# A change to a kernel

A Trainium2 kernel in Tile for eight cores. Each change is traced through the code before it is run; then its result is given, and at the end why.

## The inputs

From the reference program:

~~~python
D_MODEL = 1024
BATCH = 1
SEQ = 1024
DEPTH = 1
NSA_HEADS = 8
NSA_KV_GROUPS = 2
NSA_HEAD_DIM = 64
NSA_REP = NSA_HEADS // NSA_KV_GROUPS
N_BRANCH = 3
CMP_BLOCK = 32
CMP_STRIDE = 16
CMP_HIDDEN = 256
SLC_BLOCK = 64
SLC_TOPK = 16
WINDOW = 512
Q_BLOCK = 128
RET_HEADS = 4
RET_HEAD_DIM = 128
RET_CHUNK = 128
ROPE_BASE = 10000.0
NSA_WIDTH = NSA_HEADS * NSA_HEAD_DIM
NSA_KV_WIDTH = NSA_KV_GROUPS * NSA_HEAD_DIM
RET_WIDTH = RET_HEADS * RET_HEAD_DIM
MIX_WIDTH = NSA_WIDTH + RET_WIDTH
SPLIT_SIZES = (NSA_WIDTH, 2 * N_BRANCH * NSA_KV_WIDTH, NSA_HEADS * N_BRANCH, 3 * RET_WIDTH, RET_WIDTH)
IN_WIDTH = NSA_WIDTH + 2 * N_BRANCH * NSA_KV_WIDTH + NSA_HEADS * N_BRANCH + 3 * RET_WIDTH + RET_WIDTH
D_FF = 2816
PLE_DIM = 256
N_LN = 4
ALPHA = (2.0 * DEPTH) ** 0.25
BETA = (8.0 * DEPTH) ** -0.25
LN_EPS = 1e-5
NEG = -1e30
kernel_name = "hybrid_nsa_retention_macaron_deepnorm"
_drawn_inputs = setup_float32
def setup_float32(seed: int = 0) -> dict:
    key = jax.random.key(0)
    ks = jax.random.split(key, 16)
    f32 = jnp.float32
    nrm = lambda k, shape, s: jax.random.normal(k, shape, f32) * s
    return {
        "x": nrm(ks[0], (BATCH, SEQ, D_MODEL), 1.0),
        "p": nrm(ks[1], (DEPTH, BATCH, SEQ, PLE_DIM), 1.0),
        "ffn_w13": nrm(ks[2], (DEPTH, 2, D_MODEL, 2 * D_FF), D_MODEL ** -0.5),
        "ffn_w2": nrm(ks[3], (DEPTH, 2, D_FF, D_MODEL), BETA * D_FF ** -0.5),
        "w_in": nrm(ks[4], (DEPTH, D_MODEL, IN_WIDTH), D_MODEL ** -0.5),
        "cmp_pos": nrm(ks[5], (DEPTH, 2, CMP_BLOCK, NSA_HEAD_DIM), 0.1),
        "cmp_w1": nrm(ks[6], (DEPTH, 2, CMP_BLOCK * NSA_HEAD_DIM, CMP_HIDDEN), (CMP_BLOCK * NSA_HEAD_DIM) ** -0.5),
        "cmp_w2": nrm(ks[7], (DEPTH, 2, CMP_HIDDEN, NSA_HEAD_DIM), CMP_HIDDEN ** -0.5),
        "ret_gn_g": 1.0 + nrm(ks[8], (DEPTH, RET_WIDTH), 0.02),
        "ret_gn_b": nrm(ks[9], (DEPTH, RET_WIDTH), 0.02),
        "w_out": nrm(ks[10], (DEPTH, MIX_WIDTH, D_MODEL), BETA * MIX_WIDTH ** -0.5),
        "w_ple": nrm(ks[11], (DEPTH, PLE_DIM, D_MODEL), BETA * PLE_DIM ** -0.5),
        "w_ple_gate": nrm(ks[12], (DEPTH, D_MODEL, D_MODEL), D_MODEL ** -0.5),
        "ln_g": 1.0 + nrm(ks[13], (DEPTH, N_LN, D_MODEL), 0.02),
        "ln_b": nrm(ks[14], (DEPTH, N_LN, D_MODEL), 0.02),
    }
def setup_float32(seed=0):
    import zlib
    import numpy as np
    out = dict(_drawn_inputs(seed))
    spreads = {}
    factors = {'cmp_pos': 6.196, 'ret_gn_g': 8.0, 'ret_gn_b': 8.0}
    for name, (base, spread) in spreads.items():
        noise = np.random.default_rng([zlib.crc32(name.encode()), seed]).standard_normal(out[name].shape)
        drawn = base * np.exp(spread * noise) if base else spread * noise
        out[name] = __import__('jax').numpy.asarray(drawn.astype(out[name].dtype))
    for name, factor in factors.items():
        out[name] = (out[name] * factor).astype(out[name].dtype)
    return out
def setup_inputs():
    return {k: jnp.asarray(v).astype(jnp.bfloat16) for k, v in setup_float32(0).items()}
~~~

## The kernel

This version passes the check below. Parts that the changes do not touch are left out, as marked.

~~~python
import ml_dtypes
# ... lines 2 to 7 stand in the diff
ALU = mybir.AluOpType
AX = mybir.AxisListType
ALL = ("core_a", "core_b", "hbm")
NEG = -1e30
ALPHA = 2.0 ** 0.25
EPS = 1e-5
DFF = 2816
C_KT, C_RAW, C_V, C_ST, C_END = 0, 256, 512, 772, 1284
def input_shard_spec():
    return {"x": (None, ALL, None), "p": (None, None, ALL, None)}
def _tables():
    f = np.float32
    i = np.arange(128, dtype=np.float64)
    gamma = 1.0 - np.exp2(-5.0 - np.arange(4, dtype=np.float64))
    freqs = (10000.0 ** (-np.arange(0, 128, 2, dtype=np.float32) / 128)).astype(f)
    tab = np.zeros((8, 128, 276), f)
    cm = np.zeros((8, 128, 4, 63), f)
    pad = np.zeros((8, 1, 2, 4, 128), f)
    for n in range(8):
        pos = (128 * n + np.arange(128)).astype(f)
        ang = pos[:, None] * freqs[None, :]
        sc = 128.0 ** -0.5
        tab[n, :, 0:64] = np.cos(ang)
        tab[n, :, 64:128] = np.sin(ang)
        tab[n, :, 128:192] = np.cos(ang) * sc
        tab[n, :, 192:256] = np.sin(ang) * sc
        gch = gamma ** 128
        tab[n, :, 256:260] = gamma[None, :] ** (127 - i[:, None]) * gch[None, :] ** (-n)
        tab[n, :, 260:264] = gamma[None, :] ** (i[:, None] + 1) * gch[None, :] ** (n - 1)
        tab[n, 65:73, 264] = np.where(np.arange(8) >= n, NEG, 0.0)
        tab[n, :, 265:273] = (np.arange(8) < n).astype(f)[None, :]
        last = np.arange(63) * 16 + 31
        cm[n] = np.where(last[None, :] <= pos[:, None], 0.0, NEG)[:, None, :]
        for b in range(4):
            if n - 4 + b < 0:
                pad[n, :, :, b, :] = 1.0
    dec = np.where(i[None, :, None] - i[:, None, None] >= 0, 1.0, 0.0)
    dec = np.stack([np.where(i[None, :] >= i[:, None], g ** (i[None, :] - i[:, None]), 0.0) for g in gamma], 1)
# ... lines 46 to 52 stand in the diff
    b = ml_dtypes.bfloat16
    return (tab, dec.astype(f).reshape(128, 512), stat.astype(b), cm.reshape(8, 128, 252).astype(b),
            ind.reshape(8, 2048).astype(b), pad.reshape(8, 1, 1024).astype(b))
def kernel(tc, ins, outs):
    nc = tc.nc
    groups = [list(range(8))]
    tab_np, dec_np, stat_np, cm_np, ind_np, pad_np = _tables()
    d_tab = nc.inline_tensor(tab_np, name="c_tab")
    d_dec = nc.inline_tensor(dec_np, name="c_dec")
    d_stat = nc.inline_tensor(stat_np, name="c_stat")
    d_cm = nc.inline_tensor(cm_np, name="c_cm")
    d_ind = nc.inline_tensor(ind_np, name="c_ind")
    d_pad = nc.inline_tensor(pad_np, name="c_pad")
    x, p, out = ins["x"], ins["p"], outs[0]
    V, S, G, T = nc.vector, nc.scalar, nc.gpsimd, nc.tensor
    with tc.sbuf_pool(name="const", bufs=1) as cp, tc.sbuf_pool(name="wts", bufs=8) as wp, \
            tc.sbuf_pool(name="act", bufs=1) as ap, tc.sbuf_pool(name="rot", bufs=2) as rp:
        pid = nc.sync.partition_id()
# ... lines 71 to 83 stand in the diff
            nc.sync.dma_start(out=v, in_=src)
# ... lines 85 to 102 stand in the diff
                T.transpose(pt[:, k, :], src[:, k * 128:(k + 1) * 128], ident)
            h = (n + 1) // 2
# ... lines 105 to 152 stand in the diff
        lnb = cp.tile([128, 4096], BF, name="lnb")
        gng = cp.tile([128, 512], BF, name="gng")
        gnb = cp.tile([128, 512], BF, name="gnb")
        tab = cp.tile([128, 276], F32, name="tab")
        dec = cp.tile([128, 512], F32, name="dec")
        cm4 = cp.tile([128, 252], BF, name="cm4")
        w2c = cp.tile([128, 2, 2, 64], BF, name="w2c")
        posr = cp.tile([32, 128], BF, name="posr")
        posT = cp.tile([128, 32], BF, name="posT")
        pbias = cp.tile([128, 4], F32, name="pbias")
        G.dma_start(out=tab[:], in_=d_tab[bass.ds(gpid, 1), :, :].rearrange("o p c -> (o p) c"))
        G.dma_start(out=cm4[:], in_=d_cm[bass.ds(gpid, 1), :, :].rearrange("o p c -> (o p) c"))
        G.dma_start(out=dec[:], in_=d_dec[:, :])
# ... lines 166 to 171 stand in the diff
        G.dma_start(out=gnb[:], in_=ins["ret_gn_b"][0].partition_broadcast(128))
        mine = ap.tile([128, C_END], BF, name="mine")
        recv = ap.tile([128, 12, C_END], BF, name="recv")
        G.memset(recv[:, 0:4, :], 0.0)
        kslc = ap.tile([128, 2, 1024], BF, name="kslc")
        kwin = ap.tile([128, 2, 512], BF, name="kwin")
        vwin = ap.tile([128, 4, 130], BF, name="vwin")
        kown = ap.tile([128, 4, 128], BF, name="kown")
        kcmp = ap.tile([128, 2, 63], BF, name="kcmp")
        vcmp = ap.tile([63, 2, 65], BF, name="vcmp")
        qs = ap.tile([128, 8, 128], BF, name="qs")
# ... lines 183 to 196 stand in the diff
            class PA:
                def tile(self, shape, dt, name, tag):
                    return psA.tile(shape, dt, name=name, tag=tag, bufs={"mm": 4, "y": 1, "tp": 2}[tag])
# ... lines 200 to 210 stand in the diff
                pp = ps.tile([128, 512], F32, name="pp", tag="mm")
                for k in range(8):
                    T.matmul(pp[:, 0:n], lhsT=x1T[:, k, :], rhs=w[:, k, :], start=(k == 0), stop=(k == 7))
                return pp
            pkv = proj(512, 512)
            kvn = ap.tile([128, 512], BF, name="kvn")
            S.copy(kvn[:], pkv[:])
            pt = ps.tile([128, 8, 128], BF, name="tpp", tag="tp")
            for a in range(4):
                src = kvn[:, a * 64:(a + 1) * 64].unsqueeze(1).to_broadcast([128, 2, 64])
                dup = rp.tile([128, 2, 64], BF, name="dup")
                V.tensor_copy(dup[:], src)
                T.transpose(pt[:, a, :], dup[:].rearrange("p a b -> p (a b)"), ident)
            raw = mine[:, C_RAW:C_V].rearrange("p (a j) -> p a j", a=4)
            pe = pt[:, 0:4, :].rearrange("p a (j s) -> p a j s", s=2)
            V.tensor_copy(raw[0:64], pe[0:64, :, :, 0])
            S.copy(raw[64:128], pe[64:128, :, :, 1])
            vv = mine[:, C_V:C_ST].rearrange("p (b g d) -> p b g d", b=2, g=2)
# ... lines 229 to 231 left out
            S.copy(kwn[:], pwin[:, 0:128])
            V.tensor_copy(vv[:, 1, :, 0:64], pwin[:, 128:256].rearrange("p (g d) -> p g d", g=2))
            gate = ap.tile([128, 24], F32, name="gate")
            S.activation(gate[:], pwin[:, 256:280], ACT.Tanh, scale=0.5)
            V.tensor_scalar(gate[:], gate[:], 0.5, 0.5, ALU.mult, ALU.add)
            pt = ps.tile([128, 8, 128], BF, name="tpp", tag="tp")
            for g in range(2):
                T.transpose(pt[0:64, g, :], kvn[:, 256 + g * 64:320 + g * 64], ident)
                T.transpose(pt[64:128, 2 + g, :], kwn[:, g * 64:g * 64 + 64], ident)
            V.tensor_copy(mine[0:64, 0:256].rearrange("p (a b) -> p a b", a=2), pt[0:64, 0:2, :])
            V.tensor_copy(mine[64:128, 0:256].rearrange("p (a b) -> p a b", a=2), pt[64:128, 2:4, :])
            S.copy(kown[0:64, 0:2, :], pt[0:64, 0:2, :])
            S.copy(kown[0:64, 2:4, :], pt[64:128, 2:4, :])
            def rotate(pp, co, dst):
                xs = pp[:].rearrange("p (h t d) -> p h t d", h=4, t=2)
                cos = tab[:, co:co + 64].unsqueeze(1).to_broadcast([128, 4, 64])
                sin = tab[:, co + 64:co + 128].unsqueeze(1).to_broadcast([128, 4, 64])
                t1 = rp.tile([128, 4, 2, 64], F32, name="rt1")
                t2 = rp.tile([128, 4, 2, 64], F32, name="rt2")
# ... lines 251 to 257 left out
            def scale_heads(dst, src, c):
                V.tensor_tensor(dst[:].rearrange("p (h d) -> p h d", h=4), src[:].rearrange("p (h d) -> p h d", h=4),
                                tab[:, c:c + 4].unsqueeze(2).to_broadcast([128, 4, 128]), ALU.mult)
# ... lines 261 to 265 left out
            S.copy(vr[:], proj(2328, 512)[:])
            pst = ps.tile([128, 512], F32, name="pst", tag="mm")
            for h in range(4):
                sl = slice(h * 128, (h + 1) * 128)
                T.matmul(pst[:, sl], lhsT=kz[:, sl], rhs=vr[:, sl], start=(h == 0), stop=True, skip_group_check=True)
            S.copy(mine[:, C_ST:C_END], pst[:])
            with tc.collective(replica_groups=groups, shared_outs=[recv[:]], sems=1) as cc:
                (rs,) = cc.sems
                inc = cc.remote_dma_broadcast_einops(recv[:, 4:12, :], mine[:], remote_sem=rs, repeat="R p f -> S p R f")
                cc.wait_inc(rs, inc, acquire=[recv[:]])
            pq = proj(0, 512)
            qn = ap.tile([128, 512], BF, name="qn")
            S.mul(qn[:], pq[:], 0.125)
            pt = ps.tile([128, 8, 128], BF, name="tpp", tag="tp")
            for h in range(8):
                T.transpose(pt[0:64, h, :], qn[:, h * 64:(h + 1) * 64], ident)
            V.tensor_copy(qs[0:64], pt[0:64])
            V.tensor_copy(qw[0:64], qs[0:64])
            G.tensor_copy(qc[0:64], qs[0:64])
            qr = ap.tile([128, 512], BF, name="qr")
            rotate(proj(1304, 512), 0, qr)
            qx = ap.tile([128, 512], BF, name="qx")
            scale_heads(qx, qr, 260)
            qrT = ap.tile([128, 4, 128], BF, name="qrT")
            krT = ap.tile([128, 4, 128], BF, name="krT")
            qxT = ap.tile([128, 4, 128], BF, name="qxT")
            transpose_to(ps, qr, 4, qrT)
            transpose_to(ps, kr, 4, krT)
            transpose_to(ps, qx, 4, qxT)
            pg = proj(2840, 512)
            th = ap.tile([128, 512], F32, name="th")
            S.activation(th[:], pg[:], ACT.Tanh, scale=0.5)
            sg = ap.tile([128, 512], F32, name="sg")
            V.scalar_tensor_tensor(sg[:], th[:], 1.0, pg[:], ALU.add, ALU.mult)
            w1c = [wload(ins["cmp_w1"][0, kv].rearrange("(c p) n -> p c n", p=128)) for kv in range(2)]
            pt = ps.tile([128, 8, 128], BF, name="tpp", tag="tp")
            T.transpose(pt[:, 0, 0:32], posr[:], ident[0:32, 0:32])
            V.tensor_copy(posT[:], pt[:, 0, 0:32])
            pb = ps.tile([128, 512], F32, name="pb", tag="mm")
            for kv in range(2):
                for hf in range(2):
                    for c in range(16):
                        T.matmul(pb[:, kv * 2 + hf:kv * 2 + hf + 1], lhsT=w1c[kv][:, c, hf * 128:(hf + 1) * 128],
                                 rhs=posT[:, kv * 16 + c:kv * 16 + c + 1], start=(kv + hf + c == 0), stop=(c == 15),
# ... lines 310 to 335 stand in the diff
                    for c in range(16):
                        rhs = x2[:, kv * 2:kv * 2 + 2, c:c + 8 * 62 + 1:8]
                        T.matmul(ph[:, o:o + 126], lhsT=w1c[kv][:, c, hf * 128:(hf + 1) * 128], rhs=rhs,
# ... lines 339 to 519 stand in the diff
~~~

## The check

Each version is built for the chip and then run in the instruction-level simulator with its race detector on. The run must end, and the outputs must be finite and agree with the reference within bounds. A version can fail by a data race, a semaphore race, a deadlock, NaN or inf, wrong values, a read of memory that it has not written, or a refusal by the build. The simulator fills memory that was never written with NaN and refuses most reads of bytes that still belong to an earlier tile. Tile gives a tile its slot at its first write; tiles of one tag take their slots in the order in which the code first writes them, while other ready work may be reordered; a deadlock over slots is found when the kernel is built. The race detector takes semaphore waits and drains, with what follows from them, as order. Queue order serves between TensorE's matmuls and transposes, except in the row-tile case below; on another engine it does not order a compute instruction's write after an earlier compute instruction's read, whatever the distance. It also counts as data races, when nothing orders them, two engines on one PSUM bank and 32-partition quadrant, reads included; two matmuls from different row tiles of one tiling mode into one bank and quadrant; and two Pool instructions in which different Q7 cores both read or both write the same 16 partitions, the cores being counted from each operand's start partition. A wait on an engine's compute instruction covers its earlier compute instructions. Most reads of SBUF or PSUM bytes last written under another tensor's name are refused, padding included.

## Change 1, to the kernel above

~~~diff
--- before.py
+++ after.py
@@ -2,6 +2,7 @@
 import numpy as np
 import concourse.bass as bass
 from concourse import mybir
+from concourse.libnrt import PhysicalAddress, get_dma_mask_from_physical, logical_to_physical_core_id
 BF = mybir.dt.bfloat16
 F32 = mybir.dt.float32
 ACT = mybir.ActivationFunctionType
@@ -46,7 +47,11 @@
     eye4 = np.tile(np.eye(128, dtype=f), (1, 4))
     tri = np.where(np.arange(128)[None, :] > np.arange(128)[:, None], NEG, 0.0).astype(f)
     tri2 = np.where(np.arange(128)[None, :] > np.arange(128)[:, None], 0.0, NEG).astype(f)
-    stat = np.concatenate([eye4, np.tile(tri, (1, 4)), tri2], 1)
+    res = []
+    for c in (ALPHA, 2 * ALPHA):
+        hi = np.float32(np.float32(c).astype(ml_dtypes.bfloat16))
+        res += [np.eye(128, dtype=f) * hi, np.eye(128, dtype=f) * (f(c) - hi)]
+    stat = np.concatenate([eye4, np.tile(tri, (1, 4)), tri2] + res, 1)
     ind = np.zeros((8, 2, 8, 128), f)
     for r in range(8):
         ind[r, :, r, :] = 1.0
@@ -71,13 +76,14 @@
         gpid = nc.gpsimd.partition_id()
         xt = ap.tile([128, 1024], BF, name="x0")
         nc.sync.dma_start(out=xt[:], in_=x[0, :, :])
-        stat = cp.tile([128, 1152], BF, name="stat")
+        stat = cp.tile([128, 1664], BF, name="stat")
         nc.sync.dma_start(out=stat[:], in_=d_stat[:, :])
         ident = stat[:, 0:128]
         eye4 = stat[:, 0:512]
         tri4 = stat[:, 512:1024]
         tri = stat[:, 512:640]
         tri2 = stat[:, 1024:1152]
+        cres = [[stat[:, 1152 + 256 * i + 128 * j:1280 + 256 * i + 128 * j] for j in range(2)] for i in range(2)]
         def wload(src):
             t = wp.tile([128, 4096], BF, name="w")
             v = t[:, 0:src.shape[1] * src.shape[2]].rearrange("p (k c) -> p k c", k=src.shape[1])
@@ -85,18 +91,6 @@
             return v
         def kxn(w):
             return w.rearrange("(k p) c -> p k c", p=128)
-        def w13_loads(f):
-            w = kxn(ins["ffn_w13"][0, f])
-            res = []
-            for c in range(0, DFF, 512):
-                n = min(512, DFF - c)
-                res.append((n, wload(w[:, :, c:c + n]), wload(w[:, :, DFF + c:DFF + c + n])))
-                if c == 512 * 1:
-                    pass
-            return res
-        def w2_loads(f):
-            w = kxn(ins["ffn_w2"][0, f])
-            return [wload(w[:, k:min(k + 4, 22), :]) for k in range(0, 22, 4)]
         def transpose_to(psp, src, n, dst, tag="tp"):
             pt = psp.tile([128, 8, 128], BF, name="tpp", tag=tag)
             for k in range(n):
@@ -105,48 +99,70 @@
             V.tensor_copy(dst[:, 0:h, :], pt[:, 0:h, :])
             if n > h:
                 S.copy(dst[:, h:n, :], pt[:, h:n, :])
-        def ffn_mm(psp, xT, f):
+        def residual(y, xres, ci):
+            for j in range(2):
+                sl = slice(j * 512, (j + 1) * 512)
+                for i in range(2):
+                    T.matmul(y[:, sl], lhsT=cres[ci][i], rhs=xres[:, sl], start=(i == 0), stop=False)
+        def ffn_mm(psp, xT, xres, f):
             y = psp.tile([128, 1024], F32, name="y", tag="y")
             hT = ap.tile([128, 22, 128], BF, name="hT")
-            wa = w13_loads(f)
-            w2 = w2_loads(f)
-            k0 = 0
-            for n, a_w, u_w in wa:
+            w13 = kxn(ins["ffn_w13"][0, f])
+            w2 = kxn(ins["ffn_w2"][0, f])
+            chunks = []
+            for c in range(0, DFF, 512):
+                n = min(512, DFF - c)
+                chunks.append((c // 128, n, wload(w13[:, :, c:c + n]), wload(w13[:, :, DFF + c:DFF + c + n]),
+                               wload(w2[:, c // 128:(c + n) // 128, :])))
+            for k0, n, a_w, u_w, w2t in chunks:
                 pa = psp.tile([128, 512], F32, name="pa", tag="mm")
                 pu = psp.tile([128, 512], F32, name="pu", tag="mm")
                 for k in range(8):
                     T.matmul(pa[:, 0:n], lhsT=xT[:, k, :], rhs=a_w[:, k, :], start=(k == 0), stop=(k == 7))
                 for k in range(8):
                     T.matmul(pu[:, 0:n], lhsT=xT[:, k, :], rhs=u_w[:, k, :], start=(k == 0), stop=(k == 7))
+                if k0 == 0:
+                    residual(y, xres, 1)
                 sa = rp.tile([128, 512], BF, name="sa")
                 S.activation(sa[:, 0:n], pa[:, 0:n], ACT.Silu)
                 h = rp.tile([128, 512], BF, name="h")
                 V.tensor_tensor(h[:, 0:n], sa[:, 0:n], pu[:, 0:n], ALU.mult)
-                transpose_to(psp, h, n // 128, hT[:, k0:k0 + n // 128, :])
-                for k in range(k0, k0 + n // 128):
-                    for j in range(2):
-                        T.matmul(y[:, j * 512:(j + 1) * 512], lhsT=hT[:, k, :],
-                                 rhs=w2[k // 4][:, k % 4, j * 512:(j + 1) * 512],
-                                 start=(k == 0), stop=(k == 21))
-                k0 += n // 128
+                nk = n // 128
+                transpose_to(psp, h, nk, hT[:, k0:k0 + nk, :])
+                for j in range(2):
+                    for k in range(nk):
+                        T.matmul(y[:, j * 512:(j + 1) * 512], lhsT=hT[:, k0 + k, :], rhs=w2t[:, k, j * 512:(j + 1) * 512],
+                                 start=False, stop=(k0 + k == 21))
             return y
-        def layer_norm(y, xres, c, eps, idx, dst):
-            r = ap.tile([128, 1024], F32, name="ln_r")
+        def normalize(y, eps, dst):
             st = rp.tile([128, 2, 6], F32, name="ln_st")
             for j in range(2):
-                sl = slice(j * 512, (j + 1) * 512)
-                V.scalar_tensor_tensor(r[:, sl], xres[:, sl], c, y[:, sl], ALU.mult, ALU.add)
-                V.bn_stats(st[:, j, :], r[:, sl])
+                V.bn_stats(st[:, j, :], y[:, j * 512:(j + 1) * 512])
             mv = rp.tile([128, 4], F32, name="ln_mv")
             V.bn_aggr(mv[:, 0:2], st[:].rearrange("p a b -> p (a b)"))
             V.tensor_scalar(mv[:, 2:3], mv[:, 1:2], eps, None, ALU.add)
-            G.tensor_tensor(mv[:, 3:4], mv[:, 2:3], mhalf[:, 0:1], ALU.pow)
+            G.tensor_tensor(mv[:, 2:3], mv[:, 2:3], mhalf[:, 0:1], ALU.pow)
+            V.tensor_scalar(dst[:, 0:512], y[:, 0:512], mv[:, 0:1], mv[:, 2:3], ALU.subtract, ALU.mult)
+            G.tensor_scalar(mv[:, 3:4], mv[:, 0:1], mv[:, 2:3], -1.0, ALU.mult, ALU.mult)
+            S.activation(dst[:, 512:1024], y[:, 512:1024], ACT.Identity, bias=mv[:, 3:4], scale=mv[:, 2:3])
+        def layer_norm(psp, y, eps, idx, dst, dT):
             xh = ap.tile([128, 1024], BF, name="ln_xh")
+            normalize(y, eps, xh)
+            pt = psp.tile([128, 8, 128], BF, name="tpp", tag="tp")
+            for k in range(8):
+                T.transpose(pt[:, k, :], xh[:, k * 128:(k + 1) * 128], ident)
+                gc, bc = gbT[:, idx * 8 + k:idx * 8 + k + 1], gbT[:, 32 + idx * 8 + k:33 + idx * 8 + k]
+                if k % 2 == 0:
+                    V.tensor_scalar(dT[:, k, :], pt[:, k, :], gc, bc, ALU.mult, ALU.add)
+                else:
+                    S.activation(dT[:, k, :], pt[:, k, :], ACT.Identity, bias=bc, scale=gc)
+            affine(xh, idx, dst)
+        def affine(xh, idx, dst):
             for j in range(2):
                 sl = slice(j * 512, (j + 1) * 512)
-                V.tensor_scalar(xh[:, sl], r[:, sl], mv[:, 0:1], mv[:, 3:4], ALU.subtract, ALU.mult)
-                V.tensor_tensor(xh[:, sl], xh[:, sl], lng[:, idx * 1024 + j * 512: idx * 1024 + (j + 1) * 512], ALU.mult)
-                V.tensor_tensor(dst[:, sl], xh[:, sl], lnb[:, idx * 1024 + j * 512: idx * 1024 + (j + 1) * 512], ALU.add)
+                gl = slice(idx * 1024 + j * 512, idx * 1024 + (j + 1) * 512)
+                V.tensor_tensor(xh[:, sl], xh[:, sl], lng[:, gl], ALU.mult)
+                V.tensor_tensor(dst[:, sl], xh[:, sl], lnb[:, gl], ALU.add)
         mhalf = cp.tile([128, 4], F32, name="mhalf")
         G.memset(mhalf[:], -0.5)
         lng = cp.tile([128, 4096], BF, name="lng")
@@ -166,6 +182,10 @@
         for kv in range(2):
             G.dma_start(out=w2c[:, kv], in_=ins["cmp_w2"][0, kv].rearrange("(a p) d -> p a d", p=128))
         G.dma_start(out=posr[:], in_=ins["cmp_pos"][0].rearrange("v (c s) d -> (v c) (s d)", s=2))
+        lnr = cp.tile([64, 128], BF, name="lnr")
+        gbT = cp.tile([128, 64], F32, name="gbT")
+        G.dma_start(out=lnr[0:32], in_=ins["ln_g"][0].rearrange("l (k p) -> (l k) p", p=128))
+        G.dma_start(out=lnr[32:64], in_=ins["ln_b"][0].rearrange("l (k p) -> (l k) p", p=128))
         G.dma_start(out=lng[:], in_=ins["ln_g"][0].rearrange("l d -> (l d)").partition_broadcast(128))
         G.dma_start(out=lnb[:], in_=ins["ln_b"][0].rearrange("l d -> (l d)").partition_broadcast(128))
         G.dma_start(out=gng[:], in_=ins["ret_gn_g"][0].partition_broadcast(128))
@@ -183,14 +203,17 @@
         qw = ap.tile([128, 8, 128], BF, name="qw")
         qc = ap.tile([128, 8, 128], BF, name="qc")
         for t in (kslc, kwin, kown, kcmp):
-            V.memset(t[64:128], 1.0)
+            V.memset(t[64:128], 0.0)
+            V.memset(t[64:65], 1.0)
         G.dma_start(out=kslc[65:73], in_=d_ind[:, :].rearrange("r (g c) -> r g c", g=2))
         G.dma_start(out=kwin[65:66], in_=d_pad[bass.ds(gpid, 1), :, :].rearrange("o p (g c) -> (o p) g c", g=2))
         V.memset(vcmp[:], 1.0)
         V.memset(qs[64:128], 1.0)
-        V.tensor_scalar(qs[64:96], qs[64:96], tab[64:96, 264:265], None, ALU.mult)
+        V.tensor_scalar(qs[64:128], qs[64:128], tab[64:128, 264:265], None, ALU.mult)
         V.memset(qw[64:128], NEG)
         V.memset(qw[64:65], 0.0)
+        nmz = ap.tile([128, 24, 65], BF, name="nmz")
+        G.memset(nmz[:], 0.0)
         V.memset(qc[64:128], 0.0)
         V.memset(mine[:, C_V:C_ST], 1.0)
         with tc.psum_pool(name="psA", bufs=1) as psA:
@@ -200,11 +223,13 @@
             ps = PA()
             xT = ap.tile([128, 8, 128], BF, name="xT")
             transpose_to(ps, xt, 8, xT)
-            y = ffn_mm(ps, xT, 0)
+            pt = ps.tile([128, 8, 128], BF, name="tpp", tag="tp")
+            T.transpose(pt[:, 0, 0:64], lnr[:], ident[0:64, 0:64])
+            V.tensor_copy(gbT[:], pt[:, 0, 0:64])
+            y = ffn_mm(ps, xT, xt, 0)
             x1 = ap.tile([128, 1024], BF, name="x1")
-            layer_norm(y, xt, 2 * ALPHA, 4 * EPS, 0, x1)
             x1T = ap.tile([128, 8, 128], BF, name="xT")
-            transpose_to(ps, x1, 8, x1T)
+            layer_norm(ps, y, 4 * EPS, 0, x1, x1T)
             w_in = kxn(ins["w_in"][0])
             def proj(c0, n):
                 w = wload(w_in[:, :, c0:c0 + n])
@@ -310,26 +335,112 @@
                                  skip_group_check=True)
             V.tensor_copy(pbias[:], pb[:, 0:4])
         with tc.psum_pool(name="psB", bufs=1) as psB:
-            def st_tile(shape=(128, 512), dt=F32):
-                return psB.tile(list(shape), dt, name="stp", tag="st", bufs=2)
-            def sn_tile():
-                return psB.tile([128, 1024], F32, name="snp", tag="sn", bufs=2)
+            def pst_(tag):
+                return psB.tile([128, 512], F32, name="b_" + tag, tag=tag, bufs={"sn": 2, "st": 3, "pv": 2, "ms": 1}[tag])
             oall = ap.tile([128, 1024], BF, name="oall")
-            oacc = ap.tile([128, 8, 64], F32, name="oacc")
+            obr = ap.tile([128, 3, 8, 64], F32, name="obr")
+            mxp = ap.tile([128, 3, 8, 3], F32, name="mxp")
             mxs = ap.tile([128, 3, 8], F32, name="mxs")
-            mx2 = ap.tile([128, 3, 8], F32, name="mx2")
-            nm = ap.tile([128, 3, 8], BF, name="nm")
-            V.tensor_copy(kslc[0:64].rearrange("p g (r t) -> p r g t", r=8),
-                          recv[0:64, 4:12, 0:256].rearrange("p r (g t) -> p r g t", g=2))
+            def own_scores(q, ko, br):
+                for g in range(2):
+                    sn = pst_("sn")
+                    for h in range(4):
+                        T.matmul(sn[:, h * 128:(h + 1) * 128], lhsT=q[:, g * 4 + h, :], rhs=kown[:, ko + g, :],
+                                 start=(h == 0), stop=False, skip_group_check=True)
+                    T.matmul(sn[:], lhsT=ident, rhs=tri4, start=False, stop=True, skip_group_check=True)
+                    V.tensor_reduce(mxp[:, br, g * 4:(g + 1) * 4, 0], sn[:].rearrange("p (h k) -> p h k", h=4), AX.X, ALU.max)
+            def put_max(br, g, q, n):
+                hs = slice(g * 4, (g + 1) * 4)
+                if n > 1:
+                    V.tensor_reduce(mxs[:, br, hs], mxp[:, br, hs, 0:n], AX.X, ALU.max)
+                V.tensor_scalar(nmz[:, br * 8 + g * 4:br * 8 + g * 4 + 4, 64], mxs[:, br, hs], -1.0, None, ALU.mult)
+                pm = pst_("ms")
+                for h in range(4):
+                    T.matmul(pm[0:65, h * 128:(h + 1) * 128], lhsT=nmz[:, br * 8 + g * 4 + h, :], rhs=ident,
+                             start=(h == 0), stop=True, skip_group_check=True)
+                pmv = pm[64:65, :].rearrange("p (h t) -> p h t", h=4)
+                V.tensor_copy(q[64:65, g * 4:g * 4 + 2, :], pmv[:, 0:2])
+                S.copy(q[64:65, g * 4 + 2:g * 4 + 4, :], pmv[:, 2:4])
+            def attend(br, g, q, tl, nkeys=128):
+                pv = pst_("pv")
+                for i, (kk, msk, vt) in enumerate(tl):
+                    st = pst_("st")
+                    T.matmul(st[0:nkeys, :], lhsT=kk, rhs=q[:, g * 4:(g + 1) * 4, :], start=True, stop=msk is None)
+                    if msk is not None:
+                        T.matmul(st[0:nkeys, :], lhsT=msk, rhs=eye4, start=False, stop=True)
+                    pt = rp.tile([128, 512], BF, name="pT", bufs=4)
+                    S.activation(pt[0:nkeys, :], st[0:nkeys, :], ACT.Exp)
+                    for h in range(4):
+                        T.matmul(pv[:, h * 65:(h + 1) * 65], lhsT=pt[0:nkeys, h * 128:(h + 1) * 128], rhs=vt,
+                                 start=(i == 0 and h == 0), stop=(i == len(tl) - 1), skip_group_check=True)
+                o = pv[:, 0:260].rearrange("p (h d) -> p h d", h=4)
+                rec = rp.tile([128, 4], F32, name="rec")
+                if br == 0:
+                    den = rp.tile([128, 4], F32, name="den")
+                    V.tensor_scalar(den[:], o[:, :, 64], 1e-30, None, ALU.max)
+                    V.reciprocal(rec[:], den[:])
+                else:
+                    V.reciprocal(rec[:], o[:, :, 64])
+                V.tensor_tensor(rec[:], rec[:], gate[:].rearrange("p (g h b) -> p g h b", g=2, b=3)[:, g, :, br], ALU.mult)
+                hs = slice(g * 4, (g + 1) * 4)
+                V.tensor_tensor(obr[:, br, hs], o[:, :, 0:64], rec[:].unsqueeze(2).to_broadcast([128, 4, 64]), ALU.mult)
+                if br == 0:
+                    G.tensor_tensor(obr[:, 1, hs], obr[:, 1, hs], obr[:, 0, hs], ALU.add)
+                elif br == 2:
+                    V.tensor_tensor(oall[:, g * 256:(g + 1) * 256].rearrange("p (h d) -> p h d", h=4),
+                                    obr[:, 1, hs], obr[:, 2, hs], ALU.add)
+            own_scores(qs, 0, 1)
+            own_scores(qw, 2, 2)
+            pi = pst_("sn")
+            for h in range(4):
+                T.matmul(pi[:, h * 128:(h + 1) * 128], lhsT=krT[:, h, :], rhs=qrT[:, h, :], start=(h == 0), stop=True,
+                         skip_group_check=True)
+            inn = ap.tile([128, 512], BF, name="inn")
+            V.tensor_tensor(inn[:], pi[:], dec[:], ALU.mult)
+            im = ap.tile([128, 8, 128], BF, name="im")
+            for m in range(8):
+                G.tensor_scalar(im[:, m, :], ident, tab[:, 265 + m:266 + m], None, ALU.mult)
+            for g in range(2):
+                dst = kslc[0:64, g, :].rearrange("p (r t) -> p r t", r=8)
+                src = recv[0:64, 4:12, g * 128:(g + 1) * 128]
+                if g == 0:
+                    V.tensor_copy(dst[:, 0:4], src[:, 0:4])
+                    V.tensor_copy(dst[:, 4:8], src[:, 4:8])
+                else:
+                    S.copy(dst, src)
+            x2 = ap.tile([128, 4, 512], BF, name="x2")
+            for kv in range(2):
+                G.tensor_copy(x2[:, 2 * kv:2 * kv + 2].rearrange("p a (r j) -> p r a j", r=8),
+                              recv[:, 4:12, C_RAW + 128 * kv:C_RAW + 128 * (kv + 1)].rearrange("p r (a j) -> p r a j", a=2))
             for g in range(2):
                 nc.sync.dma_start(out=kwin[0:64, g, :].rearrange("p (b t) -> p b t", b=4),
                                   in_=recv[64:128, bass.ds(pid, 4), g * 128:(g + 1) * 128])
             nc.sync.dma_start(out=vwin[:], in_=recv[:, bass.ds(pid, 4), C_V + 130:C_ST])
-            x2 = ap.tile([128, 4, 512], BF, name="x2")
-            G.tensor_copy(x2[:].rearrange("p a (r j) -> p r a j", r=8),
-                          recv[:, 4:12, C_RAW:C_V].rearrange("p r (a j) -> p r a j", a=4))
+            def sel_scores(g):
+                for h in range(4):
+                    for j in range(2):
+                        sn = pst_("sn")
+                        T.matmul(sn[:], lhsT=qs[:, g * 4 + h, :], rhs=kslc[:, g, j * 512:(j + 1) * 512], start=True, stop=True)
+                        V.tensor_reduce(mxp[:, 1, g * 4 + h, 1 + j:2 + j], sn[:], AX.X, ALU.max)
+                put_max(1, g, qs, 3)
+            def sel_attend(g):
+                attend(1, g, qs, [(kown[:, g, :], tri, mine[:, C_V + g * 65:C_V + g * 65 + 65])] +
+                       [(kslc[:, g, b * 128:(b + 1) * 128], None, recv[:, 4 + b, C_V + g * 65:C_V + g * 65 + 65])
+                        for b in range(8)])
+            def win_scores(g):
+                for h in range(4):
+                    sn = pst_("sn")
+                    T.matmul(sn[:, 0:128], lhsT=ident, rhs=tri2, start=True, stop=False, skip_group_check=True)
+                    T.matmul(sn[:], lhsT=qw[:, g * 4 + h, :], rhs=kwin[:, g, :], start=False, stop=True, skip_group_check=True)
+                    V.tensor_reduce(mxp[:, 2, g * 4 + h, 1:2], sn[:], AX.X, ALU.max)
+                put_max(2, g, qw, 2)
+            def win_attend(g):
+                attend(2, g, qw, [(kown[:, 2 + g, :], tri, mine[:, C_V + 130 + g * 65:C_V + 195 + g * 65])] +
+                       [(kwin[:, g, b * 128:(b + 1) * 128], tri2 if b == 0 else None, vwin[:, b, g * 65:g * 65 + 65])
+                        for b in range(4)])
+            sel_scores(0)
             hid = ap.tile([128, 4, 126], BF, name="hid")
-            ph = st_tile()
+            ph = pst_("st")
             for kv in range(2):
                 for hf in range(2):
                     o = (kv * 2 + hf) * 126
@@ -339,181 +450,124 @@
                                  start=(o == 0 and c == 0), stop=(c == 15), skip_group_check=True)
                     S.activation(hid[:, kv * 2 + hf, :], ph[:, o:o + 126], ACT.Gelu_apprx_tanh,
                                  bias=pbias[:, kv * 2 + hf:kv * 2 + hf + 1])
-            pc = st_tile()
+            sel_scores(1)
+            sel_attend(0)
+            pc = pst_("sn")
             for hf in range(2):
                 T.matmul(pc[0:64, 0:126], lhsT=w2c[:, 0, hf, :], rhs=hid[:, hf, :], start=(hf == 0), stop=(hf == 1))
             V.tensor_copy(kcmp[0:64], pc[0:64, 0:126].rearrange("p (g c) -> p g c", g=2))
-            pc = st_tile()
+            pc = pst_("sn")
             for g in range(2):
                 for hf in range(2):
                     T.matmul(pc[0:63, g * 64:(g + 1) * 64], lhsT=hid[:, 2 + hf, g * 63:(g + 1) * 63], rhs=w2c[:, 1, hf, :],
                              start=(g + hf == 0), stop=(hf == 1), skip_group_check=True)
             V.tensor_copy(vcmp[:, :, 0:64], pc[0:63, 0:128].rearrange("p (g c) -> p g c", g=2))
-            def put_max(br, q):
-                V.tensor_scalar(nm[:, br, :], mxs[:, br, :], -1.0, None, ALU.mult)
-                for g in range(2):
-                    pm = st_tile()
-                    for h in range(4):
-                        T.matmul(pm[64:65, h * 128:(h + 1) * 128], lhsT=nm[:, br, g * 4 + h:g * 4 + h + 1], rhs=ident,
-                                 start=(h == 0), stop=True, skip_group_check=True)
-                    (V.tensor_copy if g else S.copy)(q[64:65, g * 4:(g + 1) * 4, :],
-                                                     pm[64:65, :].rearrange("p (h t) -> p h t", h=4))
-            def own_scores(q, ko, br, dst):
-                for g in range(2):
-                    sn = st_tile()
-                    for h in range(4):
-                        T.matmul(sn[:, h * 128:(h + 1) * 128], lhsT=q[0:65, g * 4 + h, :], rhs=kown[0:65, ko + g, :],
-                                 start=(h == 0), stop=False, skip_group_check=True)
-                    T.matmul(sn[:], lhsT=ident, rhs=tri4, start=False, stop=True, skip_group_check=True)
-                    V.tensor_reduce(dst[:, br, g * 4:(g + 1) * 4], sn[:].rearrange("p (h k) -> p h k", h=4), AX.X, ALU.max)
-            def attend(br, q, tiles, nkeys=128):
-                pv = psB.tile([128, 2, 512], F32, name="pv", tag="pv")
-                for g in range(2):
-                    tl = tiles(g)
-                    for i, (kk, msk, vt) in enumerate(tl):
-                        st = st_tile()
-                        K = kk.shape[0]
-                        T.matmul(st[0:nkeys, :], lhsT=kk, rhs=q[0:K, g * 4:(g + 1) * 4, :], start=True, stop=msk is None)
-                        if msk is not None:
-                            T.matmul(st[0:nkeys, :], lhsT=msk, rhs=eye4, start=False, stop=True)
-                        pt = rp.tile([128, 512], BF, name="pT", bufs=4)
-                        S.activation(pt[0:nkeys, :], st[0:nkeys, :], ACT.Exp)
-                        for h in range(4):
-                            T.matmul(pv[:, g, h * 65:(h + 1) * 65], lhsT=pt[0:nkeys, h * 128:(h + 1) * 128], rhs=vt,
-                                     start=(i == 0 and h == 0), stop=(i == len(tl) - 1), skip_group_check=True)
-                o = pv[:, :, 0:260].rearrange("p g (h d) -> p g h d", h=4)
-                rec = rp.tile([128, 2, 4], F32, name="rec")
-                den = rp.tile([128, 2, 4], F32, name="den")
-                V.tensor_scalar(den[:], o[:, :, :, 64], 1e-30, None, ALU.max)
-                V.reciprocal(rec[:], den[:])
-                V.tensor_tensor(rec[:], rec[:], gate[:].rearrange("p (g h b) -> p g h b", g=2, b=3)[:, :, :, br], ALU.mult)
-                for g in range(2):
-                    rb = rec[:, g, :].unsqueeze(2).to_broadcast([128, 4, 64])
-                    acc = oacc[:, g * 4:(g + 1) * 4, :]
-                    if br == 0:
-                        V.tensor_tensor(acc, o[:, g, :, 0:64], rb, ALU.mult)
-                    else:
-                        tmp = rp.tile([128, 4, 64], F32, name="otmp")
-                        V.tensor_tensor(tmp[:], o[:, g, :, 0:64], rb, ALU.mult)
-                        if br == 1:
-                            V.tensor_tensor(acc, acc, tmp[:], ALU.add)
-                        else:
-                            V.tensor_tensor(oall[:, g * 256:(g + 1) * 256].rearrange("p (h d) -> p h d", h=4),
-                                            acc, tmp[:], ALU.add)
-            for g in range(2):
-                sn = st_tile()
-                for h in range(4):
-                    T.matmul(sn[:, h * 63:(h + 1) * 63], lhsT=qc[0:65, g * 4 + h, :], rhs=kcmp[0:65, g, :],
-                             start=(h == 0), stop=False, skip_group_check=True)
-                T.matmul(sn[:, 0:252], lhsT=ident, rhs=cm4[:], start=False, stop=True, skip_group_check=True)
-                V.tensor_reduce(mx2[:, 0, g * 4:(g + 1) * 4], sn[:, 0:252].rearrange("p (h k) -> p h k", h=4), AX.X, ALU.max)
-            V.tensor_scalar(mxs[:, 0, :], mx2[:, 0, :], -1e25, None, ALU.max)
-            put_max(0, qc)
-            attend(0, qc, lambda g: [(kcmp[0:65, g, :], cm4[:, 0:63], vcmp[:, g, :])], 63)
-            own_scores(qs, 0, 1, mx2)
-            for h in range(8):
-                sn = sn_tile()
-                for j in range(2):
-                    T.matmul(sn[:, j * 512:(j + 1) * 512], lhsT=qs[0:73, h, :], rhs=kslc[0:73, h // 4, j * 512:(j + 1) * 512],
-                             start=True, stop=True)
-                V.tensor_reduce(mxs[:, 1, h:h + 1], sn[:], AX.X, ALU.max)
-            V.tensor_tensor(mxs[:, 1, :], mxs[:, 1, :], mx2[:, 1, :], ALU.max)
-            put_max(1, qs)
-            attend(1, qs, lambda g: [(kown[0:65, g, :], tri, mine[:, C_V + g * 65:C_V + g * 65 + 65])] +
-                   [(kslc[0:73, g, b * 128:(b + 1) * 128], None, recv[:, 4 + b, C_V + g * 65:C_V + g * 65 + 65]) for b in range(8)])
-            own_scores(qw, 2, 2, mx2)
-            for hp in range(4):
-                sn = sn_tile()
-                for j in range(2):
-                    h = hp * 2 + j
-                    T.matmul(sn[:, j * 512:j * 512 + 128], lhsT=ident, rhs=tri2, start=True, stop=False, skip_group_check=True)
-                    T.matmul(sn[:, j * 512:(j + 1) * 512], lhsT=qw[0:66, h, :], rhs=kwin[0:66, h // 4, :], start=False,
-                             stop=True, skip_group_check=True)
-                V.tensor_reduce(mxs[:, 2, hp * 2:hp * 2 + 2], sn[:].rearrange("p (h k) -> p h k", h=2), AX.X, ALU.max)
-            V.tensor_tensor(mxs[:, 2, :], mxs[:, 2, :], mx2[:, 2, :], ALU.max)
-            put_max(2, qw)
-            attend(2, qw, lambda g: [(kown[0:65, 2 + g, :], tri, mine[:, C_V + 130 + g * 65:C_V + 195 + g * 65])] +
-                   [(kwin[0:66, g, b * 128:(b + 1) * 128], tri2 if b == 0 else None, vwin[:, b, g * 65:g * 65 + 65]) for b in range(4)])
-            pi = st_tile()
-            for h in range(4):
-                T.matmul(pi[:, h * 128:(h + 1) * 128], lhsT=krT[:, h, :], rhs=qrT[:, h, :], start=(h == 0), stop=True,
-                         skip_group_check=True)
-            inn = ap.tile([128, 512], BF, name="inn")
-            V.tensor_tensor(inn[:], pi[:], dec[:], ALU.mult)
-            pst = st_tile()
+            pst = pst_("sn")
             for m in range(8):
-                T.matmul(pst[:], lhsT=mid[m], rhs=recv[:, 4 + m, C_ST:C_END], start=(m == 0), stop=(m == 7)) if False else None
-                im = rp.tile([128, 128], BF, name="im")
-                G.tensor_scalar(im[:], ident, tab[:, 265 + m:266 + m], None, ALU.mult)
-                T.matmul(pst[:], lhsT=im[:], rhs=recv[:, 4 + m, C_ST:C_END], start=(m == 0), stop=(m == 7))
+                T.matmul(pst[:], lhsT=im[:, m, :], rhs=recv[:, 4 + m, C_ST:C_END], start=(m == 0), stop=(m == 7))
             sp = ap.tile([128, 512], BF, name="sp")
             S.copy(sp[:], pst[:])
-            po = st_tile()
+            po = pst_("sn")
             for h in range(4):
                 sl = slice(h * 128, (h + 1) * 128)
                 T.matmul(po[:, sl], lhsT=inn[:, sl], rhs=vr[:, sl], start=(h == 0), stop=False, skip_group_check=True)
                 T.matmul(po[:, sl], lhsT=qxT[:, h, :], rhs=sp[:, sl], start=False, stop=True, skip_group_check=True)
             gst = rp.tile([128, 4, 6], F32, name="gst")
-            gmv = rp.tile([128, 4, 4], F32, name="gmv")
+            gmv = rp.tile([128, 4, 3], F32, name="gmv")
             for h in range(4):
                 V.bn_stats(gst[:, h, :], po[:, h * 128:(h + 1) * 128])
                 V.bn_aggr(gmv[:, h, 0:2], gst[:, h, :])
             V.tensor_scalar(gmv[:, :, 2], gmv[:, :, 1], EPS, None, ALU.add)
-            G.tensor_tensor(gmv[:, :, 3], gmv[:, :, 2], mhalf[:], ALU.pow)
+            G.tensor_tensor(gmv[:, :, 2], gmv[:, :, 2], mhalf[:], ALU.pow)
             on = ap.tile([128, 512], F32, name="on", tag="th")
             for h in range(4):
-                V.tensor_scalar(on[:, h * 128:(h + 1) * 128], po[:, h * 128:(h + 1) * 128], gmv[:, h, 0:1], gmv[:, h, 3:4],
+                V.tensor_scalar(on[:, h * 128:(h + 1) * 128], po[:, h * 128:(h + 1) * 128], gmv[:, h, 0:1], gmv[:, h, 2:3],
                                 ALU.subtract, ALU.mult)
-            V.tensor_tensor(on[:], on[:], gng[:], ALU.mult)
-            V.tensor_tensor(on[:], on[:], gnb[:], ALU.add)
-            V.scalar_tensor_tensor(oall[:, 512:1024], on[:], 0.5, sg[:], ALU.mult, ALU.mult)
+            G.tensor_tensor(on[:], on[:], gng[:], ALU.mult)
+            G.tensor_tensor(on[:], on[:], gnb[:], ALU.add)
+            G.tensor_tensor(oall[:, 512:1024], on[:], sg[:], ALU.mult)
+            win_scores(0)
+            for g in range(2):
+                sn = pst_("sn")
+                for h in range(4):
+                    T.matmul(sn[:, h * 63:(h + 1) * 63], lhsT=qc[:, g * 4 + h, :], rhs=kcmp[:, g, :],
+                             start=(h == 0), stop=False, skip_group_check=True)
+                T.matmul(sn[:, 0:252], lhsT=ident, rhs=cm4[:], start=False, stop=True, skip_group_check=True)
+                V.tensor_reduce(mxp[:, 0, g * 4:(g + 1) * 4, 0], sn[:, 0:252].rearrange("p (h k) -> p h k", h=4), AX.X, ALU.max)
+                V.tensor_scalar(mxs[:, 0, g * 4:(g + 1) * 4], mxp[:, 0, g * 4:(g + 1) * 4, 0], -1e25, None, ALU.max)
+                put_max(0, g, qc, 1)
+            sel_attend(1)
+            for g in range(2):
+                attend(0, g, qc, [(kcmp[:, g, :], cm4[:, 0:63], vcmp[:, g, :])], 63)
+            win_scores(1)
+            win_attend(0)
+            win_attend(1)
         with tc.psum_pool(name="psC", bufs=1) as psC:
             class PC:
                 def tile(self, shape, dt, name, tag):
                     return psC.tile(shape, dt, name=name, tag=tag, bufs={"mm": 4, "y": 1, "tp": 2}[tag])
             ps = PC()
-            oT = ap.tile([128, 8, 128], BF, name="xT")
-            transpose_to(ps, oall, 8, oT)
-            def dense(lT, w, nk):
-                pw = ps.tile([128, 1024], F32, name="y", tag="y")
-                for k in range(nk):
-                    for j in range(2):
-                        T.matmul(pw[:, j * 512:(j + 1) * 512], lhsT=lT[:, k, :], rhs=w[k // 4][:, k % 4, j * 512:(j + 1) * 512],
-                                 start=(k == 0), stop=(k == nk - 1))
-                return pw
-            wo = kxn(ins["w_out"][0])
-            y = dense(oT, [wload(wo[:, 0:4, :]), wload(wo[:, 4:8, :])], 8)
-            x2n = ap.tile([128, 1024], BF, name="x2n")
-            layer_norm(y, x1, ALPHA, EPS, 1, x2n)
-            x2T = ap.tile([128, 8, 128], BF, name="xT")
-            transpose_to(ps, x2n, 8, x2T)
-            y = ffn_mm(ps, x2T, 1)
-            x3 = ap.tile([128, 1024], BF, name="x3", tag="x0")
-            layer_norm(y, x2n, 2 * ALPHA, 4 * EPS, 2, x3)
-            x3T = ap.tile([128, 8, 128], BF, name="xT")
-            transpose_to(ps, x3, 8, x3T)
             pin = ap.tile([128, 256], BF, name="pin")
             nc.sync.dma_start(out=pin[:], in_=p[0, 0])
+            oT = ap.tile([128, 8, 128], BF, name="xT")
+            wo = kxn(ins["w_out"][0])
+            wot = [wload(wo[:, 0:4, :]), wload(wo[:, 4:8, :])]
+            y = ps.tile([128, 1024], F32, name="y", tag="y")
+            residual(y, x1, 0)
+            for k0, n in ((4, 4), (0, 2), (2, 2)):
+                transpose_to(ps, oall[:, k0 * 128:(k0 + n) * 128], n, oT[:, k0:k0 + n, :])
+                for j in range(2):
+                    for k in range(k0, k0 + n):
+                        T.matmul(y[:, j * 512:(j + 1) * 512], lhsT=oT[:, k, :], rhs=wot[k // 4][:, k % 4, j * 512:(j + 1) * 512],
+                                 start=False, stop=(k == 3))
+            x2n = ap.tile([128, 1024], BF, name="x2n")
+            x2T = ap.tile([128, 8, 128], BF, name="x2T")
+            layer_norm(ps, y, EPS, 1, x2n, x2T)
+            y = ffn_mm(ps, x2T, x2n, 1)
             pT = ap.tile([128, 2, 128], BF, name="pT2")
             transpose_to(ps, pin, 2, pT)
             wpl = wload(kxn(ins["w_ple"][0]))
             wg = kxn(ins["w_ple_gate"][0])
             wgt = [wload(wg[:, 0:4, :]), wload(wg[:, 4:8, :])]
-            e = ap.tile([128, 1024], F32, name="e", tag="x2")
-            pg = dense(x3T, wgt, 8)
+            x3 = ap.tile([128, 1024], BF, name="x3", tag="x0")
+            x3T = ap.tile([128, 8, 128], BF, name="x3T", tag="xT")
+            layer_norm(ps, y, 4 * EPS, 2, x3, x3T)
+            pes, pgs = [], []
             for j in range(2):
                 sl = slice(j * 512, (j + 1) * 512)
                 pe = ps.tile([128, 512], F32, name="pe", tag="mm")
                 for k in range(2):
                     T.matmul(pe[:], lhsT=pT[:, k, :], rhs=wpl[:, k, sl], start=(k == 0), stop=(k == 1))
+                pes.append(pe)
+            for j in range(2):
+                sl = slice(j * 512, (j + 1) * 512)
+                pg = ps.tile([128, 512], F32, name="pg", tag="mm")
+                for k in range(8):
+                    T.matmul(pg[:], lhsT=x3T[:, k, :], rhs=wgt[k // 4][:, k % 4, sl], start=(k == 0), stop=(k == 7))
+                pgs.append(pg)
+            y = ps.tile([128, 1024], F32, name="y", tag="y")
+            residual(y, x3, 1)
+            e = ap.tile([128, 1024], BF, name="e", tag="x2")
+            for j in range(2):
+                sl = slice(j * 512, (j + 1) * 512)
                 sg2 = rp.tile([128, 512], F32, name="sg2")
-                S.activation(sg2[:], pg[:, sl], ACT.Tanh, scale=0.5)
-                V.scalar_tensor_tensor(e[:, sl], sg2[:], 1.0, pe[:], ALU.add, ALU.mult)
+                S.activation(sg2[:], pgs[j][:], ACT.Tanh, scale=0.5)
+                V.scalar_tensor_tensor(e[:, sl], sg2[:], 1.0, pes[j][:], ALU.add, ALU.mult)
+                T.matmul(y[:, sl], lhsT=ident, rhs=e[:, sl], start=False, stop=True)
             fin = ap.tile([128, 1024], BF, name="fin", tag="oall")
-            layer_norm(e, x3, 2 * ALPHA, 4 * EPS, 3, fin)
+            xh = ap.tile([128, 1024], BF, name="ln_xh")
+            normalize(y, 4 * EPS, xh)
+            affine(xh, 3, fin)
             allout = ap.tile([128, 8, 1024], BF, name="allout", tag="recv")
             with tc.collective(replica_groups=groups, shared_outs=[allout[:]], sems=1) as cc:
-                (rs,) = cc.sems
-                inc = cc.remote_dma_broadcast_einops(allout[:], fin[:], remote_sem=rs, repeat="R p f -> S p R f")
-                cc.wait_inc(rs, inc, acquire=[allout[:]])
-            nc.sync.dma_start(out=out[0].rearrange("(r p) d -> p r d", p=128), in_=allout[:])
+                for arm in tc.SwitchCoreId([mybir.EngineType.Pool], n=512):
+                    me = arm.logical % 8
+                    phys = [logical_to_physical_core_id(arm.logical - me + r, arm.node_id_4, trn_type="TRN2") for r in range(8)]
+                    masks = [get_dma_mask_from_physical(q, phys[0]) for q in phys]
+                    pa = PhysicalAddress.from_phys(phys[0])
+                    cc.remote_dma(allout[:, me, :], fin[:], remote_sem=cc.sems[0], pid=pa.pnc, routing_id=pa.rid,
+                                  dma_engine_mask=masks[me])
+                    if me == 0:
+                        cc.wait_inc(cc.sems[0], sum(bin(m).count("1") for m in masks), acquire=[allout[:]])
+            with tc.If(pid == 0):
+                nc.sync.dma_start(out=out[0].rearrange("(r p) d -> p r d", p=128), in_=allout[:])
~~~

### Trace

1. The hunks in order.
   - Imports: `PhysicalAddress` and the mask helpers.
   - `_tables`: `stat` grows from 1152 to 1664 columns, with scaled identities split hi/lo.
   - `cres` slices those columns. `w13_loads` and `w2_loads` go; `ffn_mm` loads three weight tiles per chunk, in tag `w`.
   - `residual` puts c·x into `y` by matmul. `normalize` reads `y` in PSUM. `layer_norm` also writes the transposed output through `gbT`.
   - `lnr` and `gbT` are new.
   - Rows 64 to 127 of `kslc`, `kwin`, `kown`, `kcmp` and `qs` are filled anew, and `nmz` is added.
   - psB has tags sn 2, st 3, pv 2, ms 1. Attention is split by group and reordered.
   - The retention tail moves to Pool, with `gmv` now [128,4,3].
   - psC: w_out is accumulated in three parts, and the gate matmuls move to tag `mm`.
   - The last collective sends only to core 0, which alone writes `out`.

2. Residual constants. `stat` has 512+512+128 = 1152 old columns plus 4·128 = 1664. `cres[0]` starts at 1152 and `cres[1]` at 1408, ending at 1664. For each bank j, the matmul with `start=(i == 0)` clears that 2 KiB bank, and everything later uses `start=False`. FFN and final layers use index 1 (2·ALPHA with 4·EPS), and w_out uses index 0 (ALPHA with EPS). These scales agree with the removed `layer_norm` calls.

3. FFN trips. Chunk 0 has k0=0, n=512, nk=4. Chunk 2 has k0=8. The last has c=2560, k0=20, n=256, nk=2. The stop falls at k0+k=21. Each trip takes its three `w` tiles in load order over 8 slots, so slots free in the order they are requested. `residual` at k0=0 is the first write of `y`, before any hT matmul. No slot cycle appears.

4. PSUM room. psA and psC use mm 4, `y` 2 and tp 2 banks (8·128 bf16 = 2 KiB each), which is 8. psB uses 2+3+2+1 = 8. In psC, `pes` and `pgs` hold exactly four mm tiles. `transpose` and the V/S reads in `layer_norm` share one bank of `pt`; they are one tile, so the tile dependencies serialize engines on that bank. `normalize` reads both banks on Vector in `bn_stats`, then scales bank 0 on Vector and bank 1 on Scalar.

5. Does any extended row carry a bad value into K=128 matmuls? `kown` and `kcmp` have row 64 = 1 and rows 65 to 127 = 0. `qs` rows 64 to 127 are 1 times `tab[...,264]`, which is nonzero only in rows 65 to 72, so row 64 starts at 0. `kslc` gets rows 65:73 from `d_ind`; `kwin` gets row 65 from `d_pad`. `qw` rows 66 and up are NEG, but NEG·0 is finite zero. All bytes are written under their own names.

6. Maximum path. For selected attention `mxp[...,0]` comes from `own_scores`, with 1 and 2 from j=0,1, and n=3 reads those. Window: 0 and 1, n=2. Compressed: n=1 skips the reduce and `mxs` is written directly. `nmz` is zeroed before column 64 is set, so `pm[0:65]` is written wholly and row 64 is the negative maximum. `pm` starts at partition 0, and the reads `pm[64:65]` lie inside it. Vector and Scalar read one `ms` bank, serialized as in step 4.

7. Branch sum. `obr[:,1]` for g=0 is written in `sel_attend(0)` and for g=1 in `sel_attend(1)`. Both precede `attend(0, g, ...)`, which adds into it, and the window branch reads it last. `GpSimd` touches only SBUF here.

8. Retention tail. Removed: `V.scalar_tensor_tensor(oall[:, 512:1024], on[:], 0.5, sg[:], ALU.mult, ALU.mult)`. New: `G.tensor_tensor(oall[:, 512:1024], on[:], sg[:], ALU.mult)`. Has the 0.5 moved elsewhere? `sg` is still `V.scalar_tensor_tensor(sg[:], th[:], 1.0, pg[:], ALU.add, ALU.mult)` with `th = tanh(0.5·pg)`, so `sg` = 2·pg·sigmoid(pg). `gng` and `gnb` are loaded unscaled. The rsqrt line, `mhalf` and EPS keep their scale, and any factor before `bn_stats` would be normalized away. `wot` is loaded raw, and the NSA half of `oall` is not doubled. The factor is nowhere, so the retention half is twice its value.

9. Does LayerNorm hide it? It would only if the whole of `y` doubled. Here `residual(y, x1, 0)` stays at ALPHA and the attention half is unchanged, with EPS, so the direction of `y` changes. The gain and bias of the group norm are drawn 8 times larger, so `on` is near 8 in size and the gated value a few units. Through w_out that is of the order of ALPHA·x1, so doubling it moves `x2n` grossly.

10. Final layer: `e` is (tanh+1)·pe = 2·sigmoid·pe, with residual 2·ALPHA and 4·EPS, so its missing half is accounted for. This is unlike step 8.

11. Space. Adding: `stat` 1024, `lnr`+`gbT` 512, `nmz` 3120, `obr` 6144, `mxp` 288, `im` 2048, `x2T` 2048 = 15184 bytes. Gone: `ln_r` 4096, `oacc` 2048, `otmp` 2048, rotating `im` 512, `mx2`+`nm` 144 = 8848. The net is about +6.3 KB. Main sums: weights 65536, const 26792, act near 102.8 KB, rot near 21.5 KB, about 216.6 KB in all. The Trainium skill's SBUF page gives about 208 KiB (212992 bytes) usable of 224 KiB. Some of these tiles stand in left-out lines, so this stays open as a possible refusal, with the exact allocator limit not given.

12. Last collective. Each arm writes row `me` of core 0's `allout`, eight distinct rows, and core 0 waits on the sum of all mask bits before its `If` copies out. Whether one increment per mask bit is posted is not printed, so nothing is claimed from it.

13. Weighing: the lost 0.5 of step 8 is certain on every schedule and raises no fault of order, so it would show as finite wrong output. The space question of step 11 would come earlier if real, but it cannot be settled from the printed lines. The forecast is wrong values.

Verdict before the run: it gives wrong values (chance of passing: 4 in 100).

### Result

The version was refused by the build.

~~~text
ValueError: Not enough space for pool "rot" with 21.125 kb per partition, max_allocated=0 in MemoryType.SB. There was 17.15625 kb per partition left
Pool allocated at kernel.py:83
~~~

## Trying a fix

Step 11 left this open: `rot` asks 21.125 KB, 17.15625 is left, 4064 bytes short. `sg2` holds two slots of 2048; in the equally large slots of `rt1`, idle by then, it frees 4096. Step 8's lost 0.5, hidden by the refusal, returns with the old Vector line.

~~~diff
--- before.py
+++ after.py
@@ -486,5 +486,5 @@
             G.tensor_tensor(on[:], on[:], gng[:], ALU.mult)
             G.tensor_tensor(on[:], on[:], gnb[:], ALU.add)
-            G.tensor_tensor(oall[:, 512:1024], on[:], sg[:], ALU.mult)
+            V.scalar_tensor_tensor(oall[:, 512:1024], on[:], 0.5, sg[:], ALU.mult, ALU.mult)
             win_scores(0)
             for g in range(2):
@@ -551,5 +551,5 @@
             for j in range(2):
                 sl = slice(j * 512, (j + 1) * 512)
-                sg2 = rp.tile([128, 512], F32, name="sg2")
+                sg2 = rp.tile([128, 512], F32, name="sg2", tag="rt1")
                 S.activation(sg2[:], pgs[j][:], ACT.Tanh, scale=0.5)
                 V.scalar_tensor_tensor(e[:, sl], sg2[:], 1.0, pes[j][:], ALU.add, ALU.mult)
~~~

`rot` falls to 17.125 KB, 32 bytes under the room. The two `rotate` calls end long before `sg2`, so the shared tag closes no slot cycle. The Vector line reads only SBUF and restores the gate's scale; Tile orders it after the Pool writes of `on`. The main risk left is the last collective, whose count over mask bits and whose `If` on `pid` the printed text cannot confirm. Chance of passing: 76 in 100.

The patched version passed the check.

The run confirms that `rot` now fits and the outputs pass; the patched version was not run on a chip. The patch cures the shortage and gives up one part of the change, the Pool multiply into `oall`. Giving `x2T` the tag `xT` would free another 2048 bytes. No run tested the restored 0.5 alone. "The two `rotate` calls" guesses at left-out lines: one call is printed.

## Why change 1 failed

Every tag of an SBUF pool takes its largest tile, padded to 32 bytes, times its buffers, and the SBUF pools open at the same time must together fit in a partition. That padded sum gives the message's size for `rot` exactly. The change added a net 8896 bytes to the pools opened before `rot` and took 2560 from `rot` itself, through `otmp` and the rotating `im`: a net 6336 over all pools. `sg2` had slots of its own in the earlier passing kernel too, where the smaller total left room for them.

On a chip. The build refuses this version, so no program exists and nothing reaches a chip.

The trace in hindsight. Step 11 reached the place and dropped it. It totalled "about 216.6 KB in all" against 212992 bytes, an excess of about 3.6 KB, then wrote "this stays open as a possible refusal". Step 13 said the question "cannot be settled from the printed lines" and forecast wrong values, although a refusal comes before any run.

An exact sum makes the refusal near certain. The tiles whose `tile()` calls are printed come to 26848 bytes for const, 65536 for weights, 99552 for act and 21632 for rot: 213568, already 576 over the 208 KiB that the Trainium skill's SBUF page calls usable. `kwn`, `vr`, `kr` and `kz`, whose uses show their widths, likely add 3328 as bf16 tiles, for 216896. With them the message implies a limit of about 212832; the 160-byte gap from 208 KiB is not explained.

Step 8's lost 0.5 is a second, separate fault by the code. The patched version restores it, but no run had the space mended and the factor missing, so its effect on the check was not shown.

To carry over. When a change adds tiles to pools already near 208 KiB per partition, add up every pool open at the same time in padded bytes, tag by tag and buffer by buffer. A sum over the limit is a build refusal and ranks ahead of any fault that only a run can show.
